# Rescheduling of the filler work around the state chain in the mixer: diagonal-block inversion steps, and the order of the last outputs against the output projection

A Trainium2 kernel in Tile, reviewed for correctness before it was run.

## The reference

~~~python
import math
import jax, jax.numpy as jnp
from jax import lax
import numpy as np
D_MODEL = 1024
BATCH = 1
SEQ = 2048
DEPTH = 1
N_MIXERS = 2
RMS_EPS = 1e-6
DN_HEAD_DIM = 128
DN_HEADS = D_MODEL // DN_HEAD_DIM
DN_WIDTH = DN_HEADS * DN_HEAD_DIM
DN_CONV = 4
DN_CHUNK = 64
DN_IN = 4 * DN_WIDTH + 2 * DN_HEADS
SWA_HEAD_DIM = 64
SWA_HEADS = D_MODEL // SWA_HEAD_DIM
SWA_KV_HEADS = SWA_HEADS // 8
SWA_GROUP = SWA_HEADS // SWA_KV_HEADS
SWA_QKV = (SWA_HEADS + 2 * SWA_KV_HEADS) * SWA_HEAD_DIM
WINDOW = 128
SWA_BLOCK = WINDOW
NUM_BUCKETS = 32
MAX_DISTANCE = 128
D_FF = 4 * D_MODEL
N_DN_LAYERS = (DEPTH + N_MIXERS - 1) // N_MIXERS
N_SWA_LAYERS = DEPTH // N_MIXERS
kernel_name = 'hybrid_gdn_swa_sink_t5_sqrelu'
def rms_norm(x, w):
    xf = x.astype(jnp.float32)
    y = xf * lax.rsqrt(jnp.mean(xf * xf, axis=-1, keepdims=True) + RMS_EPS)
    return (y * w.astype(jnp.float32)).astype(x.dtype)
def l2_normalize(t):
    return t * lax.rsqrt(jnp.sum(t * t, axis=-1, keepdims=True) + RMS_EPS)
def causal_depthwise_conv(x, w):
    k = w.shape[0]
    return lax.conv_general_dilated(
        x, w[:, None, :].astype(x.dtype), window_strides=(1,), padding=[(k - 1, 0)],
        dimension_numbers=('NWC', 'WIO', 'NWC'), feature_group_count=x.shape[-1])
def chunk_gated_delta_rule(q, k, v, beta, g):
    B, S, H, DK = q.shape
    DV = v.shape[-1]
    C = DN_CHUNK
    N = S // C
    def to_chunks(t):
        return t.reshape(B, N, C, H, -1).transpose(0, 3, 1, 2, 4)
    q = to_chunks(q) * (DK ** -0.5)
    k = to_chunks(k)
    v = to_chunks(v)
    beta = beta.reshape(B, N, C, H).transpose(0, 3, 1, 2)
    gc = jnp.cumsum(g.reshape(B, N, C, H).transpose(0, 3, 1, 2), axis=-1)
    causal = jnp.tril(jnp.ones((C, C), dtype=bool))
    strict = jnp.tril(jnp.ones((C, C), dtype=bool), -1)
    decay = jnp.exp(jnp.where(causal, gc[..., :, None] - gc[..., None, :], -jnp.inf))
    k_beta = k * beta[..., None]
    lower = jnp.where(strict, jnp.einsum('bhnid,bhnjd->bhnij', k_beta, k) * decay, 0.0)
    eye = jnp.eye(C, dtype=jnp.float32)
    rhs = jnp.concatenate([v * beta[..., None], k_beta * jnp.exp(gc)[..., None]], axis=-1)
    sol = lax.linalg.triangular_solve(lower + eye, rhs, left_side=True, lower=True, unit_diagonal=True)
    u, w = sol[..., :DV], sol[..., DV:]
    attn = jnp.einsum('bhnid,bhnjd->bhnij', q, k) * decay
    q_dec = q * jnp.exp(gc)[..., None]
    k_dec = k * jnp.exp(gc[..., -1:] - gc)[..., None]
    g_last = jnp.exp(gc[..., -1])
    xs = tuple(jnp.moveaxis(t, 2, 0) for t in (q_dec, k_dec, u, w, attn, g_last))
    def step(state, inp):
        q_c, k_c, u_c, w_c, a_c, gl = inp
        v_new = u_c - jnp.einsum('bhck,bhkv->bhcv', w_c, state)
        o_c = jnp.einsum('bhck,bhkv->bhcv', q_c, state) + jnp.einsum('bhij,bhjv->bhiv', a_c, v_new)
        state = state * gl[..., None, None] + jnp.einsum('bhck,bhcv->bhkv', k_c, v_new)
        return state, o_c
    s0 = jnp.zeros((B, H, DK, DV), jnp.float32)
    _, o = lax.scan(step, s0, xs)
    return o.transpose(1, 0, 3, 2, 4).reshape(B, S, H, DV)
def gated_deltanet(h, w_in, conv_w, a_log, dt_bias, norm_w, w_out):
    B, S, _ = h.shape
    proj = h @ w_in
    qkv = jax.nn.silu(causal_depthwise_conv(proj[..., :3 * DN_WIDTH], conv_w))
    z = proj[..., 3 * DN_WIDTH:4 * DN_WIDTH]
    b = proj[..., 4 * DN_WIDTH:4 * DN_WIDTH + DN_HEADS]
    a = proj[..., 4 * DN_WIDTH + DN_HEADS:]
    q, k, v = jnp.split(qkv.astype(jnp.float32), 3, axis=-1)
    q = l2_normalize(q.reshape(B, S, DN_HEADS, DN_HEAD_DIM))
    k = l2_normalize(k.reshape(B, S, DN_HEADS, DN_HEAD_DIM))
    v = v.reshape(B, S, DN_HEADS, DN_HEAD_DIM)
    beta = jax.nn.sigmoid(b.astype(jnp.float32))
    g = -jnp.exp(a_log.astype(jnp.float32)) * jax.nn.softplus(a.astype(jnp.float32) + dt_bias.astype(jnp.float32))
    o = chunk_gated_delta_rule(q, k, v, beta, g)
    zf = z.reshape(B, S, DN_HEADS, DN_HEAD_DIM).astype(jnp.float32)
    o = o * lax.rsqrt(jnp.mean(o * o, axis=-1, keepdims=True) + RMS_EPS) * norm_w.astype(jnp.float32) * jax.nn.silu(zf)
    return o.reshape(B, S, DN_WIDTH).astype(h.dtype) @ w_out
def t5_causal_bucket(dist):
    n = jnp.maximum(dist, 0)
    max_exact = NUM_BUCKETS // 2
    large = max_exact + (jnp.log(jnp.maximum(n, 1).astype(jnp.float32) / max_exact)
                         / math.log(MAX_DISTANCE / max_exact) * (NUM_BUCKETS - max_exact)).astype(jnp.int32)
    large = jnp.minimum(large, NUM_BUCKETS - 1)
    return jnp.where(n < max_exact, n, large)
def sliding_window_sink_attention(h, w_qkv, b_qkv, sinks, w_out, b_out, rel_bias):
    B, S, _ = h.shape
    NB = S // SWA_BLOCK
    qkv = h @ w_qkv + b_qkv
    q = qkv[..., :SWA_HEADS * SWA_HEAD_DIM].reshape(B, NB, SWA_BLOCK, SWA_KV_HEADS, SWA_GROUP, SWA_HEAD_DIM)
    k = qkv[..., SWA_HEADS * SWA_HEAD_DIM:(SWA_HEADS + SWA_KV_HEADS) * SWA_HEAD_DIM]
    v = qkv[..., (SWA_HEADS + SWA_KV_HEADS) * SWA_HEAD_DIM:]
    k = k.reshape(B, NB, SWA_BLOCK, SWA_KV_HEADS, SWA_HEAD_DIM)
    v = v.reshape(B, NB, SWA_BLOCK, SWA_KV_HEADS, SWA_HEAD_DIM)
    pad = ((0, 0), (1, 0), (0, 0), (0, 0), (0, 0))
    kk = jnp.concatenate([jnp.pad(k[:, :-1], pad), k], axis=2)
    vv = jnp.concatenate([jnp.pad(v[:, :-1], pad), v], axis=2)
    logits = jnp.einsum('bnqhgd,bnkhd->bnhgqk', q, kk).astype(jnp.float32) * (SWA_HEAD_DIM ** -0.5)
    qi = jnp.arange(SWA_BLOCK)[:, None]
    kj = jnp.arange(2 * SWA_BLOCK)[None, :]
    dist = qi + SWA_BLOCK - kj
    bias = rel_bias[t5_causal_bucket(dist)].astype(jnp.float32)
    bias = bias.transpose(2, 0, 1).reshape(SWA_KV_HEADS, SWA_GROUP, SWA_BLOCK, 2 * SWA_BLOCK)
    key_pos = jnp.arange(NB)[:, None] * SWA_BLOCK - SWA_BLOCK + kj
    valid = ((dist >= 0) & (dist < WINDOW))[None] & (key_pos >= 0)[:, None, :]
    logits = jnp.where(valid[None, :, None, None], logits + bias, -jnp.inf)
    sink = sinks.astype(jnp.float32).reshape(SWA_KV_HEADS, SWA_GROUP)[None, None, :, :, None, None]
    m = jnp.maximum(jnp.max(logits, axis=-1, keepdims=True), sink)
    p = jnp.exp(logits - m)
    p = p / (jnp.sum(p, axis=-1, keepdims=True) + jnp.exp(sink - m))
    out = jnp.einsum('bnhgqk,bnkhd->bnqhgd', p.astype(vv.dtype), vv)
    out = out.reshape(B, S, SWA_HEADS * SWA_HEAD_DIM)
    return out @ w_out + b_out
def squared_relu_mlp(h, w_up, w_down):
    return jnp.square(jax.nn.relu(h @ w_up)) @ w_down
def setup_inputs(seed: int = 0) -> dict:
    key = jax.random.key(seed)
    ks = jax.random.split(key, 18)
    f32 = jnp.float32
    def nrm(k, shape, scale):
        return jax.random.normal(k, shape, f32) * scale
    x = nrm(ks[0], (BATCH, SEQ, D_MODEL), 1.0)
    norm_mix = 1.0 + nrm(ks[1], (DEPTH, D_MODEL), 0.02)
    norm_mlp = 1.0 + nrm(ks[2], (DEPTH, D_MODEL), 0.02)
    norm_final = 1.0 + nrm(ks[3], (D_MODEL,), 0.02)
    dn_w_in = nrm(ks[4], (N_DN_LAYERS, D_MODEL, DN_IN), D_MODEL ** -0.5)
    dn_conv_w = nrm(ks[5], (N_DN_LAYERS, DN_CONV, 3 * DN_WIDTH), DN_CONV ** -0.5)
    dn_a_log = jnp.log(jax.random.uniform(ks[6], (N_DN_LAYERS, DN_HEADS), f32, 1.0, 16.0))
    dt = jnp.exp(jax.random.uniform(ks[7], (N_DN_LAYERS, DN_HEADS), f32, math.log(1e-3), math.log(1e-1)))
    dn_dt_bias = dt + jnp.log(-jnp.expm1(-dt))
    dn_norm_w = 1.0 + nrm(ks[8], (N_DN_LAYERS, DN_HEAD_DIM), 0.02)
    dn_w_out = nrm(ks[9], (N_DN_LAYERS, DN_WIDTH, D_MODEL), DN_WIDTH ** -0.5)
    swa_w_qkv = nrm(ks[10], (N_SWA_LAYERS, D_MODEL, SWA_QKV), D_MODEL ** -0.5)
    swa_b_qkv = nrm(ks[11], (N_SWA_LAYERS, SWA_QKV), 0.02)
    swa_sinks = nrm(ks[12], (N_SWA_LAYERS, SWA_HEADS), 0.5)
    swa_w_out = nrm(ks[13], (N_SWA_LAYERS, SWA_HEADS * SWA_HEAD_DIM, D_MODEL), (SWA_HEADS * SWA_HEAD_DIM) ** -0.5)
    swa_b_out = nrm(ks[14], (N_SWA_LAYERS, D_MODEL), 0.02)
    rel_bias = nrm(ks[15], (NUM_BUCKETS, SWA_HEADS), 0.5)
    mlp_w_up = nrm(ks[16], (DEPTH, D_MODEL, D_FF), D_MODEL ** -0.5)
    mlp_w_down = nrm(ks[17], (DEPTH, D_FF, D_MODEL), D_FF ** -0.5)
    return {'x': x, 'norm_mix': norm_mix, 'norm_mlp': norm_mlp, 'norm_final': norm_final,
            'dn_w_in': dn_w_in, 'dn_conv_w': dn_conv_w, 'dn_a_log': dn_a_log, 'dn_dt_bias': dn_dt_bias,
            'dn_norm_w': dn_norm_w, 'dn_w_out': dn_w_out,
            'swa_w_qkv': swa_w_qkv, 'swa_b_qkv': swa_b_qkv, 'swa_sinks': swa_sinks,
            'swa_w_out': swa_w_out, 'swa_b_out': swa_b_out, 'rel_bias': rel_bias,
            'mlp_w_up': mlp_w_up, 'mlp_w_down': mlp_w_down}
def reference(x, norm_mix, norm_mlp, norm_final, dn_w_in, dn_conv_w, dn_a_log, dn_dt_bias, dn_norm_w,
              dn_w_out, swa_w_qkv, swa_b_qkv, swa_sinks, swa_w_out, swa_b_out, rel_bias,
              mlp_w_up, mlp_w_down):
    for i in range(DEPTH):
        h = rms_norm(x, norm_mix[i])
        j = i // N_MIXERS
        if i % N_MIXERS == 0:
            y = gated_deltanet(h, dn_w_in[j], dn_conv_w[j], dn_a_log[j], dn_dt_bias[j], dn_norm_w[j], dn_w_out[j])
        else:
            y = sliding_window_sink_attention(h, swa_w_qkv[j], swa_b_qkv[j], swa_sinks[j], swa_w_out[j],
                                              swa_b_out[j], rel_bias)
        x = x + y
        x = x + squared_relu_mlp(rms_norm(x, norm_mlp[i]), mlp_w_up[i], mlp_w_down[i])
    return rms_norm(x, norm_final)
_drawn_inputs = setup_inputs
def setup_inputs(seed=0):
    import zlib
    import numpy as np
    out = dict(_drawn_inputs(seed))
    spreads = {}
    factors = {'norm_mix': 2.88, 'norm_mlp': 9.692, 'norm_final': 9.054, 'dn_norm_w': 4.8}
    for name, (base, spread) in spreads.items():
        noise = np.random.default_rng([zlib.crc32(name.encode()), seed]).standard_normal(out[name].shape)
        drawn = base * np.exp(spread * noise) if base else spread * noise
        out[name] = __import__('jax').numpy.asarray(drawn.astype(out[name].dtype))
    for name, factor in factors.items():
        out[name] = (out[name] * factor).astype(out[name].dtype)
    return out
~~~

## The kernel before

This version passed the check below.

~~~python
from contextlib import ExitStack
import concourse.bass as bass
import concourse.tile as tile
from concourse import mybir
from concourse._compat import with_exitstack
F32 = mybir.dt.float32
F32R = mybir.dt.float32r
I32 = mybir.dt.int32
AF = mybir.ActivationFunctionType
ALU = mybir.AluOpType
MULT, ADD, SUB = ALU.mult, ALU.add, ALU.subtract
PSUM = bass.MemoryType.PSUM
DRAM = bass.MemoryType.DRAM
P = 128
D = 1024
KS = D // P
NH = 8
TB = 1024
NT = TB // P
HB = 512
HT = HB // P
HP = 2
NC = HP * HT
DFF = 4096
FT = 2
EPS = 1e-6
NEG = -1e30
@with_exitstack
def tile_kernel(ctx: ExitStack, tc: tile.TileContext, x, w_in, w_out, w_up, w_down, n_mlp, n_fin, consts, out):
    nc = tc.nc
    T = x.shape[0]
    nblk = T // TB
    pe, act, dve, pool, sp = nc.tensor, nc.scalar, nc.vector, nc.gpsimd, nc.sync
    cp = ctx.enter_context(tc.tile_pool(name="cp", bufs=1))
    hp = ctx.enter_context(tc.tile_pool(name="hp", bufs=2))
    wp = ctx.enter_context(tc.tile_pool(name="wp", bufs=3))
    sm = ctx.enter_context(tc.tile_pool(name="sm", bufs=2))
    dp = ctx.enter_context(tc.tile_pool(name="dp", bufs=1, space=DRAM))
    pp = ctx.enter_context(tc.tile_pool(name="pp", bufs=3, space=PSUM))
    cst = cp.tile([P, 777], F32, name="cst")
    ident, tri, e0, stk = cst[:, 0:128], cst[:, 128:256], cst[:, 256:512], cst[0:32, 512:528]
    nmix, cw, dnw = cst[:, 528:536], cst[:, 536:632], cst[:, 632:633]
    alog, dtb, wba_raw = cst[:, 633:641], cst[:, 641:649], cst[:, 649:777].rearrange("p (k c) -> p k c", k=KS)
    mhalf = cp.tile([P, 1], F32, name="mhalf")
    pool.memset(mhalf, -0.5)
    ones = cp.tile([P, P], F32, name="ones")
    pool.memset(ones, 1.0)
    phalf = cp.tile([P, 8], F32, name="phalf")
    pool.memset(phalf, 0.5)
    dnwh = cp.tile([P, 1], F32, name="dnwh")
    nexpa = cp.tile([P, NH], F32, name="nexpa")
    wba = cp.tile([P, KS, 32], F32R, name="wba")
    def constants():
        dve.tensor_scalar_mul(dnwh, dnw, 0.5)
        act.activation(nexpa, alog, AF.Exp)
        dve.tensor_scalar_mul(nexpa, nexpa, -1.0)
        dve.tensor_copy(wba[:, :, 0:16], wba_raw)
        dve.tensor_tensor(wba[:, :, 16:32], wba_raw, wba[:, :, 0:16].bitcast(F32), op=SUB)
    tail = cp.tile([P, 3 * NH, 3], F32, name="tail")
    pool.memset(tail, 0.0)
    S = []
    for h in range(NH):
        s = cp.tile([P, P], F32, name=f"S{h}")
        pool.memset(s, 0.0)
        S.append(s)
    o_d = dp.tile([NH, P, T], F32, name="o_d")
    x1_d = dp.tile([T, D], F32, name="x1_d")
    gc_d = dp.tile([2 * nblk, NH * HT, P], F32, name="gc_d")
    eg_d = dp.tile([2 * nblk, NH * HT, P], F32, name="eg_d")
    win_d = [[dp.tile([P, 2, D], F32, name=f"wi{p}_{h}") for h in range(NH)] for p in range(4)]
    wout_d = [dp.tile([P, 2, D], F32, name=f"wo{n}") for n in range(8)]
    banks = dict(pj=3, kq=3, po=2)
    def big(tag):
        return pp.tile([P, 512], F32, name=tag, tag=tag, bufs=banks[tag])
    def split(dst_h, dst_l, src):
        pool.tensor_scalar(dst_h, src, 1.0, 0.0, op0=MULT, op1=ADD)
        pool.tensor_tensor(dst_l, src, dst_h.bitcast(F32), op=SUB)
    def parts():
        w2 = wp.tile([P, 2, D], F32R, name="w2", tag="w2", bufs=3)
        return w2, w2[:, 0, :], w2[:, 1, :]
    def weights(src, f=1, keep=None):
        raw = wp.tile([P, D], F32, name="wr", tag="wr", bufs=2)
        sp.dma_start(raw if f == 1 else raw.rearrange("p (f c) -> p f c", f=f), src)
        w2, wh, wl = parts()
        split(wh, wl, raw)
        if keep is not None:
            sp.dma_start(keep, w2.bitcast(F32))
        return wh, wl
    def kept_weights(kept):
        w2, wh, wl = parts()
        sp.dma_start(w2.bitcast(F32), kept)
        return wh, wl
    def dense(ps, lhs, rhs, first=True, last=True):
        n = len(lhs)
        for i in range(n):
            (ah, al), (bh, bl) = lhs[i], rhs[i]
            pe.matmul(ps, ah, bh, start=first and i == 0, stop=False)
            pe.matmul(ps, al, bh, start=False, stop=False)
            pe.matmul(ps, ah, bl, start=False, stop=last and i == n - 1)
    def half_tiles():
        hh = hp.tile([P, KS, HB], F32R, name="hh", tag="hh")
        hl = hp.tile([P, KS, HB], F32R, name="hl", tag="hl")
        return hh, hl
    def rsqrt(y, m):
        n = m.shape[-1]
        h = sm.tile([P, n], F32, name="rh", tag=f"rh{n}")
        dve.tensor_scalar_mul(h, m, -0.5)
        dve.tensor_scalar(y.bitcast(I32), m.bitcast(I32), -0.5, float(0x5f3759df), op0=MULT, op1=ADD)
        for _ in range(3):
            t = sm.tile([P, n], F32, name="rt", tag=f"rt{n}")
            if n == 1:
                dve.tensor_scalar(t, y, y, h, op0=MULT, op1=MULT)
            else:
                dve.tensor_tensor(t, y, y, op=MULT)
                dve.tensor_tensor(t, t, h, op=MULT)
            dve.scalar_tensor_tensor(y, t, 1.5, y, op0=ADD, op1=MULT)
    def rstd_of(ssq, use_pool=False):
        n = ssq.shape[-1]
        m = sm.tile([P, n], F32, name="rm", tag=f"rm{n}")
        dve.tensor_scalar(m, ssq, 1.0 / D, EPS, op0=MULT, op1=ADD)
        r = sm.tile([P, n], F32, name="rst", tag=f"rst{n}", bufs=3)
        if use_pool:
            pool.tensor_tensor(r, m, mhalf, op=ALU.pow)
        else:
            rsqrt(r, m)
        return r
    def enter_first(ip, hh, hl):
        xs = [ip.tile([P, D], F32, name=f"x{i}") for i in range(HT)]
        xn = [ip.tile([P, D], F32, name=f"xn{i}") for i in range(HT)]
        for i in range(HT):
            sp.dma_start(xs[i], x[i * P:(i + 1) * P, :])
            if i == 1:
                sp.dma_start(cst, consts)
        for i in range(HT):
            ssq = sm.tile([P, 1], F32, name="ssq", tag="ssq", bufs=3)
            if i % 2:
                dve.scalar_tensor_tensor(xn[i], xs[i], 1.0, xs[i], op0=MULT, op1=MULT, accum_out=ssq)
            else:
                act.activation(xn[i], xs[i], AF.Square, accum_out=ssq)
            dve.tensor_scalar_mul(xn[i], xs[i], rstd_of(ssq, True))
        constants()
        for k in range(KS):
            ps = big(("kq", "pj", "po")[k % 3])
            for i in range(HT):
                pe.transpose(ps[:, i * P:(i + 1) * P], xn[i][:, k * P:(k + 1) * P], ident)
            act.activation(hh[:, k, :], ps, AF.Copy, scale=nmix[:, k:k + 1])
            dve.scalar_tensor_tensor(hl[:, k, :], ps, nmix[:, k:k + 1], hh[:, k, :].bitcast(F32),
                                     op0=MULT, op1=SUB)
    def norm_transpose(i, src, xn, wcol, hh, hl, tag):
        ssq = sm.tile([P, 1], F32, name="ssq", tag="ssq", bufs=3)
        act.activation(xn, src, AF.Square, accum_out=ssq)
        dve.tensor_scalar_mul(xn, src, rstd_of(ssq))
        yield
        ti = slice(i * P, (i + 1) * P)
        for k4 in range(0, KS, 4):
            ps = big(tag)
            for k in range(4):
                pe.transpose(ps[:, k * P:(k + 1) * P], xn[:, (k4 + k) * P:(k4 + k + 1) * P], ident)
            for k in range(4):
                src_, w = ps[:, k * P:(k + 1) * P], wcol[:, k4 + k:k4 + k + 1]
                act.activation(hh[:, k4 + k, ti], src_, AF.Copy, scale=w)
                dve.scalar_tensor_tensor(hl[:, k4 + k, ti], src_, w, hh[:, k4 + k, ti].bitcast(F32),
                                         op0=MULT, op1=SUB)
            yield
    def half_square(junk, d, ss, i, cs):
        q = cs.start // 512
        act.activation(junk, d, AF.Square, accum_out=ss[:, i % 2, q:q + 1])
    def norm_pair(i0, xs, ss, place, nb, hh, hl):
        ssq = sm.tile([P, 2], F32, name="ssq2", tag="ssq2")
        dve.tensor_reduce(ssq, ss, axis=mybir.AxisListType.X, op=ADD)
        r = rstd_of(ssq)
        for i in range(2):
            xn = place()
            dve.scalar_tensor_tensor(xn, xs[i], r[:, i:i + 1], nb, op0=MULT, op1=MULT)
            ti = slice((i0 + i) * P, (i0 + i + 1) * P)
            for k4 in range(0, KS, 4):
                ps = big("kq")
                for k in range(4):
                    pe.transpose(ps[:, k * P:(k + 1) * P], xn[:, (k4 + k) * P:(k4 + k + 1) * P], ident)
                p3 = ps.rearrange("p (k t) -> p k t", k=4)
                act.copy(hh[:, k4:k4 + 4, ti], p3)
                dve.tensor_tensor(hl[:, k4:k4 + 4, ti], p3, hh[:, k4:k4 + 4, ti].bitcast(F32), op=SUB)
    def squares():
        return [sm.tile([P, 2, 2], F32, name="ss", tag=f"ss{i}") for i in range(2)]
    def gates(ap, sb, hT, out):
        def g_(tag, bufs=1):
            return ap.tile([P, NH * HT], F32, name=tag, tag=tag, bufs=bufs)
        bat = ap.tile([32, HB], F32, name="bat", tag="scr", bufs=1)
        ps = big("po")
        for k in range(KS):
            for p in range(2):
                pe.matmul(ps[0:32, :], wba[:, k, :], hT[p][:, k, :],
                          start=k == 0 and p == 0, stop=k == KS - 1 and p == 1)
        act.copy(bat, ps[0:32, :])
        yield
        ps = big("po")
        for t in range(HT):
            pe.matmul(ps[:, t * 16:(t + 1) * 16], bat[:, t * P:(t + 1) * P], stk, start=True, stop=True)
        ba = ap.tile([P, HT, 16], F32, name="ba", tag="ba", bufs=1)
        dve.tensor_copy(ba.rearrange("p t c -> p (t c)"), ps[:, 0:HT * 16])
        b_v = ba[:, :, 0:8].rearrange("p t h -> p h t")
        a_v = ba[:, :, 8:16].rearrange("p t h -> p h t")
        def v3(a):
            return a.rearrange("p (h t) -> p h t", h=NH)
        beta, a, e, u, lnu, g = g_("beta", 2), g_("ga"), g_("ge"), g_("gu"), g_("gl"), g_("gg")
        act.activation(v3(beta), b_v, AF.Exp, scale=-1.0)
        dve.tensor_scalar_add(beta, beta, 1.0)
        dve.reciprocal(beta, beta)
        dve.tensor_tensor(v3(a), a_v, dtb.unsqueeze(2).to_broadcast([P, NH, HT]), op=ADD)
        dve.tensor_scalar(e, a, -1.0, 0.0, op0=MULT, op1=ADD)
        dve.tensor_tensor(e, e, a, op=ALU.min)
        act.activation(e, e, AF.Exp)
        dve.tensor_scalar_add(u, e, 2.0)
        dve.reciprocal(u, u)
        dve.tensor_tensor(u, u, e, op=MULT)
        dve.tensor_tensor(e, u, u, op=MULT)
        dve.tensor_scalar_mul(lnu, e, 1.0 / 15)
        for n in (13, 11, 9, 7, 5, 3):
            dve.scalar_tensor_tensor(lnu, lnu, 1.0 / n, e, op0=ADD, op1=MULT)
        dve.tensor_scalar(lnu, lnu, 1.0, 2.0, op0=ADD, op1=MULT)
        dve.tensor_tensor(lnu, lnu, u, op=MULT)
        dve.scalar_tensor_tensor(g, a, 0.0, lnu, op0=ALU.max, op1=ADD)
        dve.tensor_tensor(v3(g), v3(g), nexpa.unsqueeze(2).to_broadcast([P, NH, HT]), op=MULT)
        yield
        ps = big("po")
        n = NH * HT
        pe.matmul(ps[:, 0:n], tri, g, start=True, stop=True)
        pe.matmul(ps[:, n:2 * n], ones, g, start=True, stop=True)
        pe.matmul(ps[0:n, 256:384], g, tri, start=True, stop=True)
        gct = ap.tile([n, P], F32, name="gct", tag="gct", bufs=1)
        dve.tensor_copy(gct, ps[0:n, 256:384])
        act.dma_start(gc_d[sb], gct)
        egt_ = ap.tile([n, P], F32, name="egr", tag="egr", bufs=1)
        act.activation(egt_, gct, AF.Exp)
        act.dma_start(eg_d[sb], egt_)
        gc, gl = g_("ga"), g_("ge")
        dve.tensor_copy(gc, ps[:, 0:n])
        dve.tensor_copy(gl, ps[:, n:2 * n])
        ngc, neg, egl, egt = g_("ngc", 2), g_("neg", 2), g_("egl", 2), g_("egt", 2)
        dve.tensor_scalar_mul(ngc, gc, -1.0)
        dve.tensor_tensor(egl, gl, gc, op=SUB)
        act.activation(egl, egl, AF.Exp)
        act.activation(neg, gc, AF.Exp)
        act.activation(egt, gl, AF.Exp)
        dve.tensor_scalar_mul(neg, neg, -1.0)
        out.update(beta=beta, ngc=ngc, neg=neg, egl=egl, egt=egt)
        yield
    def project(hT, part, h, sb):
        wh, wl = weights(w_in[part, h], keep=win_d[part][h]) if sb == 0 else kept_weights(win_d[part][h])
        ps = big("pj")
        dense(ps, [(wh[:, k * P:(k + 1) * P], wl[:, k * P:(k + 1) * P]) for k in range(KS)],
              [(hT[0][:, k, :], hT[1][:, k, :]) for k in range(KS)])
        return ps
    def conv_part(ap, hT, part, h, dst, sb):
        f = part * NH + h
        raw = ap.tile([P, HB + 3], F32, name="raw", tag="raw")
        pool.tensor_copy(raw[:, 0:3], tail[:, f, :])
        ps = project(hT, part, h, sb)
        act.copy(raw[:, 3:HB + 3], ps)
        act.activation(dst, ps, AF.Copy, scale=cw[:, 4 * f + 3:4 * f + 4])
        pool.tensor_copy(tail[:, f, :], raw[:, HB:HB + 3])
        for k in range(3):
            dve.scalar_tensor_tensor(dst, raw[:, k:k + HB], cw[:, 4 * f + k:4 * f + k + 1], dst,
                                     op0=MULT, op1=ADD)
        th = raw[:, 0:HB]
        act.activation(th, dst, AF.Tanh, scale=0.5)
        dve.scalar_tensor_tensor(dst, th, 1.0, dst, op0=ADD, op1=MULT)
    def invert_diagonal(ap, u):
        R = 32 // NC
        mt = u["mt"]
        xc = ap.tile([P, 32, NC], F32, name="xc", tag="z", bufs=1)
        for b in range(4):
            r = slice(32 * b, 32 * b + 32)
            act.copy(xc[r], mt[r, :, 32 * b:32 * b + 32].rearrange("p t i -> p i t"))
        pr = wp.tile([P, 32, 32], F32, name="pr", tag="xt", bufs=4)
        dve.transpose(pr, xc.unsqueeze(2).to_broadcast([P, 32, R, NC]))
        pool.memset(pr.rearrange("p i j -> p (i j)")[:, 0:1024:33], 1.0)
        tt = ap.tile([P, NC, 32], F32, name="tt", tag="tt")
        pool.tensor_copy(tt.rearrange("p c j -> p (c j)"), e0)
        yield
        tmp = ap.tile([P, NC, 32], F32, name="tmp", tag="tmp", bufs=1)
        for i in range(1, 32):
            n = i // R + 1
            dve.tensor_tensor(tmp[:, 0:n, 0:i + 1], tt[:, 0:n, 0:i + 1],
                              pr[:, i, 0:i + 1].unsqueeze(1).to_broadcast([P, n, i + 1]), op=MULT)
            dve.tensor_reduce(tt[:, 0:n, i], tmp[:, 0:n, 0:i + 1], axis=mybir.AxisListType.X, op=ADD)
            if i % 2 or i > 16:
                yield
        u["tt"] = tt
    def invert(ap, mt, tt, uf, t64):
        R = 32 // NC
        tr = ap.tile([P, NC, R, NC], F32, name="tr", tag="z", bufs=1)
        dve.transpose(tr.rearrange("p c r t -> p (c r t)"), tt.rearrange("p c j -> p (c j)"))
        tcm = ap.tile([P, NC, 32], F32, name="tcm", tag="tcm", bufs=1)
        act.copy(tcm.rearrange("p t (c r) -> p c r t", c=NC), tr)
        uc = ap.tile([P, NC, 32], F32, name="uc", tag="uc", bufs=1)
        dve.transpose(uc.rearrange("p t j -> p (t j)"), tcm.rearrange("p t j -> p (t j)"))
        for b in range(4):
            r = slice(32 * b, 32 * b + 32)
            act.copy(uf[r, :, 32 * b:32 * b + 32], uc[r])
            if b < 2:
                act.copy(t64[r, :, 32 * b:32 * b + 32], tcm[r])
        yield
        def v(ps, r, n):
            return ps[r, 0:NC * n].rearrange("p (t j) -> p t j", t=NC)
        z = ap.tile([P, NC, 32], F32, name="z", tag="z", bufs=1)
        ps = big("kq")
        for a in (0, 2):
            ra, rd = slice(32 * a, 32 * a + 32), slice(32 * a + 32, 32 * a + 64)
            for t in range(NC):
                pe.matmul(ps[rd, t * 32:(t + 1) * 32], mt[ra, t, rd], tcm[ra, t, :], start=True, stop=True,
                          tile_position=(32 * a, 32 * a + 32))
            act.copy(z[rd], v(ps, rd, 32))
        yield
        ps = big("kq")
        for a in (0, 2):
            ra, rd = slice(32 * a, 32 * a + 32), slice(32 * a + 32, 32 * a + 64)
            for t in range(NC):
                pe.matmul(ps[ra, t * 32:(t + 1) * 32], z[rd, t, :], uc[rd, t, :], start=True, stop=True,
                          tile_position=(32 * a + 32, 32 * a))
                if a == 0:
                    pe.matmul(ps[rd, t * 32:(t + 1) * 32], uc[rd, t, :], z[rd, t, :], start=True, stop=True,
                              tile_position=(32, 32))
            act.copy(uf[ra, :, rd], v(ps, ra, 32))
            if a == 0:
                act.copy(t64[32:64, :, 0:32], v(ps, rd, 32))
        yield
        z2 = wp.tile([P, NC, 64], F32, name="z2", tag="xt", bufs=4)
        lo, hi = slice(0, 64), slice(64, 128)
        ps = big("kq")
        for t in range(NC):
            pe.matmul(ps[hi, t * 64:(t + 1) * 64], mt[lo, t, hi], t64[:, t, :], start=True, stop=True,
                      tile_position=(0, 64))
        act.copy(z2[hi], v(ps, hi, 64))
        yield
        ps = big("kq")
        for t in range(NC):
            pe.matmul(ps[lo, t * 64:(t + 1) * 64], z2[hi, t, :], uf[hi, t, hi], start=True,
                      stop=True, tile_position=(64, 0))
        act.copy(uf[lo, :, hi], v(ps, lo, 64))
    def sl(t):
        return slice(t * P, (t + 1) * P)
    def flat(a):
        return a.rearrange("p t i -> p (t i)")
    def head(ap, name, bufs=1):
        return ap.tile([P, NC, P], F32, name=name, tag=name, bufs=bufs)
    def row(ap, dram, name, sb, c0, bufs=1):
        r = head(ap, name, bufs)
        act.dma_start(flat(r), dram[sb, c0:c0 + NC, :].rearrange("t i -> (t i)").partition_broadcast(P))
        return r
    def prepare(ap, sb, h, gt):
        c0 = h * HT
        dt_ = row(ap, gc_d, "dt_", sb, c0, 2)
        pool.affine_select(dt_, dt_, [[0, NC], [1, P]], ALU.is_ge, NEG, base=0, channel_multiplier=-1)
        for t in range(NC):
            act.activation(dt_[:, t, :], dt_[:, t, :], AF.Exp, bias=gt["ngc"][:, c0 + t:c0 + t + 1])
        u = dict(dt=dt_, mt=head(ap, "mt", 2), beta=gt["beta"][:, c0:c0 + NC])
        for n, w, bufs in (("n2", 2 * NC, 3), ("rk", NC, 2), ("cc", NC, 3), ("ncc", NC, 1)):
            u[n] = sm.tile([P, w], F32, name=n, tag=n, bufs=bufs)
        return u
    def key_matrices(u, k2, j):
        cs = slice(j * HT, (j + 1) * HT)
        mt, cc, ncc, n2 = u["mt"], u["cc"][:, cs], u["ncc"][:, cs], u["n2"][:, cs]
        ps = big("kq")
        for t in range(HT):
            s = sl(j * HT + t)
            pe.matmul(ps[:, sl(t)], k2[:, s], k2[:, s], start=True, stop=True)
        for t in range(HT):
            dve.scalar_tensor_tensor(mt[:, j * HT + t, :], ps[:, sl(t)], 1.0, ident, op0=MULT, op1=MULT,
                                     accum_out=n2[:, t:t + 1])
        dve.tensor_scalar_add(n2, n2, 4.0 * EPS)
        dve.reciprocal(cc, n2)
        dve.tensor_tensor(cc, cc, u["beta"][:, cs], op=MULT)
        dve.tensor_scalar_mul(ncc, cc, -1.0)
        for t in range(HT):
            c = j * HT + t
            dve.scalar_tensor_tensor(mt[:, c, :], ps[:, sl(t)], ncc[:, t:t + 1], u["dt"][:, c, :],
                                     op0=MULT, op1=MULT)
    def key_norms(u):
        dve.tensor_scalar_mul(u["rk"], u["n2"][:, 0:NC], 0.25)
        pool.tensor_tensor(u["rk"], u["rk"], phalf[:, 0:NC], op=ALU.pow)
    def query_norms(ap, u, q2, j):
        ps = big("kq")
        sq = ap.tile([P, HB], F32, name="sq", tag="scr", bufs=1)
        act.activation(sq, q2[:, j * HB:(j + 1) * HB], AF.Square)
        for t in range(HT):
            pe.matmul(ps[:, t:t + 1], sq[:, sl(t)], ones[:, 0:1], start=True, stop=True)
        c = NC + j * HT
        dve.tensor_scalar_add(u["n2"][:, c:c + HT], ps[:, 0:HT], 4.0 * EPS)
    def prepare2(ap, sb, h, q2, k2, v2, gt, u, ub, t64):
        c0 = h * HT
        dt_, rk = u["dt"], u["rk"]
        yield from invert(ap, u["mt"], u["tt"], ub, t64)
        yield
        qe = row(ap, eg_d, "qe", sb, c0)
        (dve if c0 == NH * HT - NC and sb % 2 else pool).tensor_tensor(flat(qe), flat(qe), q2, op=MULT)
        kt, vt = head(ap, "kt"), head(ap, "vt")
        for dst, src, sc in ((vt, v2, lambda c: rk[:, c:c + 1]), (kt, k2, lambda c: gt["egl"][:, c0 + c:c0 + c + 1])):
            for hf in range(2):
                ps = big("po")
                for t in range(HT):
                    pe.transpose(ps[:, sl(t)], src[:, sl(hf * HT + t)], ident)
                for t in range(HT):
                    c = hf * HT + t
                    act.activation(dst[:, c, :], ps[:, sl(t)], AF.Copy, scale=sc(c))
        yield
        for hf in range(2):
            ps = big("kq")
            for t in range(HT):
                s = sl(hf * HT + t)
                pe.matmul(ps[:, sl(t)], k2[:, s], q2[:, s], start=True, stop=True)
            cs = slice(hf * HT, (hf + 1) * HT)
            dve.tensor_tensor(flat(dt_[:, cs, :]), ps, flat(dt_[:, cs, :]), op=MULT)
        u.update(ub=ub, qe=qe, kt=kt, vt=vt, at=dt_, k2=k2, gt=gt, c0=c0)
    def chain(ap, h0, u, fill):
        def col(name, c):
            return u["gt"][name][:, u["c0"] + c:u["c0"] + c + 1]
        po = [big("po") for _ in range(HP)]
        for t in range(HT):
            ts_ = slice(t * P, (t + 1) * P)
            cs = [j * HT + t for j in range(HP)]
            st = [S[h0 + j] for j in range(HP)]
            ys, vrs = [], []
            for j, c in enumerate(cs):
                ps = big("kq")
                pe.matmul(ps[:, 0:P], u["k2"][:, c * P:(c + 1) * P], st[j], start=True, stop=True)
                y = ap.tile([P, P], F32, name="y", tag="y")
                dve.scalar_tensor_tensor(y, ps[:, 0:P], col("neg", c), u["vt"][:, c, :], op0=MULT, op1=ADD)
                ys.append(y)
            fill(3)
            for j, c in enumerate(cs):
                pe.matmul(po[j][:, ts_], u["qe"][:, c, :], st[j], start=True, stop=False)
            for j, c in enumerate(cs):
                ps = big("kq")
                pe.matmul(ps[:, 0:P], u["ub"][:, c, :], ys[j], start=True, stop=True)
                vr = ap.tile([P, P], F32, name="vr", tag="vr")
                act.activation(vr, ps[:, 0:P], AF.Copy, scale=u["cc"][:, c:c + 1])
                vrs.append(vr)
            for j, c in enumerate(cs):
                ps = big("kq")
                pe.matmul(ps[:, 0:P], u["kt"][:, c, :], vrs[j], start=True, stop=True)
                dve.scalar_tensor_tensor(st[j], st[j], col("egt", c), ps[:, 0:P], op0=MULT, op1=ADD)
            fill(2)
            for j, c in enumerate(cs):
                pe.matmul(po[j][:, ts_], u["at"][:, c, :], vrs[j], start=False, stop=True)
        os_ = [ap.tile([P, HT, P], F32, name="o", tag="o") for _ in range(HP)]
        ms = sm.tile([P, NC], F32, name="ms", tag="ms")
        for j in range(HP):
            for t in range(HT):
                c = j * HT + t
                act.activation(os_[j][:, t, :], po[j][:, t * P:(t + 1) * P], AF.Square, accum_out=ms[:, c:c + 1])
        nq = sm.tile([P, NC], F32, name="nq", tag="nq")
        dve.tensor_scalar_mul(nq, u["n2"][:, NC:2 * NC], EPS * P)
        dve.scalar_tensor_tensor(nq, ms, 1.0 / P, nq, op0=MULT, op1=ADD)
        rq = sm.tile([P, NC], F32, name="rq", tag="rq")
        rsqrt(rq, nq)
        for j in range(HP):
            for t in range(HT):
                c = j * HT + t
                act.activation(os_[j][:, t, :], po[j][:, t * P:(t + 1) * P], AF.Copy, scale=rq[:, c:c + 1])
        return os_
    def gate(ap, hT, h, sb):
        z2 = ap.tile([P, HB], F32, name="z2s", tag="z2s", bufs=3)
        ps = project(hT, 3, h, sb)
        act.activation(z2, ps, AF.Tanh, scale=0.5)
        dve.scalar_tensor_tensor(z2, z2, 1.0, ps, op0=ADD, op1=MULT)
        return z2
    def finish(sb, h, o, z2):
        ps = big("kq")
        for t in range(HT):
            pe.transpose(ps[:, t * P:(t + 1) * P], o[:, t, :], ident)
        dve.scalar_tensor_tensor(z2, ps, dnwh[:, 0:1], z2, op0=MULT, op1=MULT)
        act.dma_start(o_d[h, :, sb * HB:(sb + 1) * HB], z2)
    def load_outputs(pool_, sb):
        oh, ol = half_tiles()
        for h in range(NH):
            orw = pool_.tile([P, HB], F32, name="orw", tag="raw", bufs=2)
            act.dma_start(orw, o_d[h, :, sb * HB:(sb + 1) * HB])
            act.copy(oh[:, h, :], orw)
            dve.tensor_tensor(ol[:, h, :], orw, oh[:, h, :].bitcast(F32), op=SUB)
        return oh, ol
    def split_out(n):
        cs, f2 = slice(n // 4 * 512, n // 4 * 512 + 512), n % 4
        weights(w_out[f2 * 256:(f2 + 1) * 256, cs].rearrange("(f p) c -> p f c", p=P), 2, wout_d[n])
    def out_project(oh, ol, dst, done=None):
        for n2 in range(2):
            cs = slice(n2 * 512, (n2 + 1) * 512)
            pss = [big(("pj", "po")[i // 2]) for i in range(HT)]
            for f2 in range(4):
                wh, wl = kept_weights(wout_d[4 * n2 + f2])
                ws = [(wh[:, f * 512:(f + 1) * 512], wl[:, f * 512:(f + 1) * 512]) for f in range(2)]
                for i in range(HT):
                    c = slice(i * P, (i + 1) * P)
                    dense(pss[i], [(oh[:, h, c], ol[:, h, c]) for h in range(2 * f2, 2 * f2 + 2)], ws,
                          f2 == 0, f2 == 3)
                    if f2 == 3:
                        d = dst(i, cs)
                        dve.tensor_tensor(d, pss[i], d, op=ADD)
                        if done:
                            done(i, cs, d)
                if f2 % 2:
                    yield
    def mixer(blk, hT):
        with tc.tile_pool(name="ap", bufs=2) as ap:
            ub = ap.tile([P, NC, P], F32, name="ub", bufs=1)
            pool.memset(ub, 0.0)
            t64 = ap.tile([64, NC, 64], F32, name="t64", bufs=1)
            pool.memset(t64, 0.0)
            prev, ready = None, []
            def finish_ready():
                for r in ready:
                    finish(*r)
                ready.clear()
            def wind_up(stages, rows_of, sb, h, hT, qkv, gt, u):
                def fill(n):
                    for _ in range(n):
                        next(rows_of, None)
                fill(1)
                z = [gate(ap, hT, h, sb)]
                for _ in stages:
                    pass
                z.append(gate(ap, hT, h + 1, sb))
                os_ = chain(ap, h, u, fill)
                return [(sb, h + j, os_[j], z[j]) for j in range(HP)]
            def stages_of(sb, h, hT, qkv, gt, u):
                return prepare2(ap, sb, h, *qkv, gt, u, ub, t64)
            gt, hT2 = None, half_tiles()
            for s in range(2):
                sb = 2 * blk + s
                for h in range(0, NH, HP):
                    qkv, n = [], 0
                    stages = stages_of(*prev) if prev is not None else iter(())
                    late = s == 0 and h == HP
                    if not late:
                        next(stages, None)
                    if s == 0:
                        xt = wp.tile([P, D], F32, name="xt", tag="xt", bufs=4)
                        r0 = (sb + 1) * HB + h // HP * P
                        sp.dma_start(xt, x[r0:r0 + P, :])
                        xt_steps = norm_transpose(
                            h // HP, xt, wp.tile([P, D], F32, name="xn", tag="xt", bufs=4), nmix, *hT2, "po")
                    for part in (1, 0, 2):
                        d = ap.tile([P, HP * HB], F32, name=f"c{part}", tag=f"c{part}")
                        qkv.append(d)
                        for j in range(HP):
                            conv_part(ap, hT, part, h + j, d[:, j * HB:(j + 1) * HB], sb)
                            n += 1
                            if s == 0 and n in (1, 2, 4):
                                next(xt_steps)
                            if late and n < 3:
                                for _ in range(12 * n):
                                    next(rows_of, None)
                            if not late or n > 1:
                                next(stages, None)
                            if s == 0 and h == 0 and n <= 3:
                                if n == 1:
                                    gt = {}
                                    g_steps = gates(ap, sb, hT, gt)
                                next(g_steps)
                            if n == 3:
                                u = prepare(ap, sb, h, gt)
                                key_matrices(u, qkv[0], 0)
                            if n == 4:
                                key_matrices(u, qkv[0], 1)
                                key_norms(u)
                                rows_of = invert_diagonal(ap, u)
                                finish_ready()
                            if blk == 0 and s == 1 and n in (2, 5):
                                split_out(h // HP * 2 + n // 5)
                            if n > 4:
                                query_norms(ap, u, qkv[1], n - 5)
                            if s == 0 and h == NH - HP and n >= 4:
                                if n == 4:
                                    gt2 = {}
                                    g_steps = gates(ap, sb + 1, hT2, gt2)
                                next(g_steps, None)
                    if prev is not None:
                        ready += wind_up(stages, rows_of, *prev)
                    if prev is not None:
                        for _ in rows_of:
                            pass
                    prev = sb, h, hT, (qkv[1], qkv[0], qkv[2]), gt, u
                if s == 0:
                    for _ in g_steps:
                        pass
                    hT, gt = hT2, gt2
            o0 = load_outputs(ap, 2 * blk)
            ready += wind_up(stages_of(*prev), iter(()), *prev)
            def rows(i):
                return slice(2 * blk * HB + i * P, 2 * blk * HB + (i + 1) * P)
            x0 = []
            for i in range(HT):
                x0.append(ap.tile([P, D], F32, name="x0h", tag=("c2", "c0")[i % 2]))
                sp.dma_start(x0[i], x[rows(i), :])
            ss = squares()
            def done(i, cs, d):
                act.dma_start(x1_d[rows(i), cs], d)
                half_square(ap.tile([P, 512], F32, name="sq", tag="scr", bufs=1), d, ss[i // 2], i, cs)
            n = 0
            for _ in out_project(*o0, lambda i, cs: x0[i][:, cs], done):
                n += 1
                if n == 2:
                    finish_ready()
                    o1 = load_outputs(ap, 2 * blk + 1)
                    nb = ap.tile([P, D], F32, name="nb", tag="vt", bufs=1)
                    sp.dma_start(nb, n_mlp.to_broadcast([P, D]))
            h2 = half_tiles()
            for i in range(0, HT, 2):
                norm_pair(i, x0[i:i + 2], ss[i // 2], lambda: ap.tile([P, D], F32, name="xn", tag="c1"), nb, *h2)
            x1 = []
            for i in range(HT):
                x1.append(wp.tile([P, D], F32, name="x1h", tag="xt", bufs=4))
                r0 = (2 * blk + 1) * HB + i * P
                sp.dma_start(x1[i], x[r0:r0 + P, :])
        return o1, x1, h2
    def mlp_block(blk, o1, x1b, h2a):
        with tc.tile_pool(name="xp", bufs=1) as xp:
            x1 = [xp.tile([P, D], F32, name=f"x1_{i}") for i in range(HT)] + x1b
            h2 = [h2a]
            with tc.tile_pool(name="mp", bufs=2) as mp:
                nb = mp.tile([P, D], F32, name="nb", tag="nfin", bufs=1)
                sp.dma_start(nb, n_mlp.to_broadcast([P, D]))
                ss = squares()
                def done(i, cs, d):
                    half_square(mp.tile([P, 512], F32, name="sq", tag="r"), d, ss[i // 2], i, cs)
                for _ in out_project(*o1, lambda i, cs: x1[HT + i][:, cs], done):
                    pass
                for i in range(HT):
                    r0 = blk * TB + i * P
                    sp.dma_start(x1[i], x1_d[r0:r0 + P, :])
                nfb = DFF // (P * FT)
                def up(fb):
                    us, ds, ws = [], [], []
                    for j in range(FT):
                        ws.append(weights(w_up[fb * FT + j]))
                        us.append([mp.tile([P, TB], F32R, name=n, tag=n, bufs=2 * FT) for n in ("uh", "ul")])
                    def part(j, hf):
                        (wh, wl), (uh, ul), (hh, hl) = ws[j], us[j], h2[hf]
                        hs = slice(hf * HB, (hf + 1) * HB)
                        ps = big("pj")
                        dense(ps, [(wh[:, k * P:(k + 1) * P], wl[:, k * P:(k + 1) * P]) for k in range(KS)],
                              [(hh[:, k, :], hl[:, k, :]) for k in range(KS)])
                        r = mp.tile([P, HB], F32, name="r", tag="r")
                        act.activation(r, ps, AF.Relu)
                        act.activation(r, r, AF.Square)
                        act.copy(uh[:, hs], r)
                        dve.tensor_tensor(ul[:, hs], r, uh[:, hs].bitcast(F32), op=SUB)
                    if fb == 0:
                        for j in range(FT):
                            part(j, 0)
                        h2.append(half_tiles())
                        for i in range(0, HT, 2):
                            norm_pair(i, x1[HT + i:HT + i + 2], ss[i // 2],
                                      lambda: mp.tile([P, D], F32, name="xn", tag="dh", bufs=3), nb, *h2[1])
                        for j in range(FT):
                            part(j, 1)
                    else:
                        for j in range(FT):
                            for hf in range(2):
                                part(j, hf)
                    for j in range(FT):
                        ft = fb * FT + j
                        raw = wp.tile([P, D], F32, name="wr", tag="wr", bufs=2)
                        sp.dma_start(raw, w_down[ft * P:(ft + 1) * P, :])
                        if fb == nfb - 1 and j == FT - 1:
                            _, dh, dl = parts()
                        else:
                            dh, dl = [mp.tile([P, D], F32R, name=n, tag=n, bufs=3) for n in ("dh", "dl")]
                        split(dh, dl, raw)
                        ds.append((dh, dl))
                    return us, ds
                def down(us, ds, last, after=None):
                    if last:
                        nfin = mp.tile([P, D], F32, name="nfin", tag="nfin", bufs=1)
                        sp.dma_start(nfin, n_fin.to_broadcast([P, D]))
                    for i in range(NT):
                        if last:
                            ssq = sm.tile([P, 2], F32, name="ssqf", tag="ssqf")
                        for nh in range(2):
                            ps = big("kq")
                            hs = slice(nh * 512, (nh + 1) * 512)
                            dense(ps, [(uh[:, i * P:(i + 1) * P], ul[:, i * P:(i + 1) * P]) for uh, ul in us],
                                  [(dh[:, hs], dl[:, hs]) for dh, dl in ds])
                            dst = x1[i][:, hs]
                            dve.tensor_tensor(dst, ps, dst, op=ADD)
                            if last:
                                y = mp.tile([P, HB], F32, name="yo", tag="r")
                                act.activation(y, dst, AF.Square, accum_out=ssq[:, nh:nh + 1])
                        if last:
                            m = sm.tile([P, 1], F32, name="mf", tag="mf")
                            dve.tensor_tensor(m, ssq[:, 0:1], ssq[:, 1:2], op=ADD)
                            r = rstd_of(m, True)
                            r0 = blk * TB + i * P
                            for nh in range(2):
                                hs = slice(nh * 512, (nh + 1) * 512)
                                dve.scalar_tensor_tensor(x1[i][:, hs], x1[i][:, hs], r, nfin[:, hs],
                                                         op0=MULT, op1=MULT)
                                (sp, act)[nh].dma_start(out[r0:r0 + P, hs], x1[i][:, hs])
                        if after:
                            after(i)
                prev, hT = None, None
                for fb in range(nfb):
                    cur = up(fb)
                    after = None
                    if fb == nfb - 1 and blk + 1 < nblk:
                        hT = half_tiles()
                        after = first_half(blk + 1, hT)
                    if prev is not None:
                        down(*prev, False, after)
                    prev = cur
                down(*prev, True)
                return hT
    def first_half(blk, hT):
        xs = {}
        def load(i):
            xs[i] = wp.tile([P, D], F32, name="xt", tag="wr", bufs=2)
            r0 = blk * TB + i * P
            sp.dma_start(xs[i], x[r0:r0 + P, :])
        load(0)
        load(1)
        def step(n):
            if n % 2:
                i = n // 2
                for _ in norm_transpose(i, xs[i], wp.tile([P, D], F32, name="xn", tag="w2", bufs=3), nmix, *hT, "pj"):
                    pass
                if i + 2 < HT:
                    load(i + 2)
        return step
    hT = half_tiles()
    with tc.tile_pool(name="ip", bufs=1) as ip:
        enter_first(ip, *hT)
    for blk in range(nblk):
        hT = mlp_block(blk, *mixer(blk, hT))
def layouts(x, norm_mix, norm_mlp, norm_final, dn_w_in, dn_conv_w, dn_a_log, dn_dt_bias, dn_norm_w, dn_w_out,
            mlp_w_up, mlp_w_down):
    import numpy as np
    w = np.asarray(dn_w_in)[0]
    seq = x.shape[1]
    cst = np.zeros((P, 777), np.float32)
    cst[:, 0:128] = np.eye(P)
    cst[:, 128:256] = np.triu(np.ones((P, P)))
    for p in range(P):
        for c in range(NT):
            cst[p, 256 + 32 * c + 4 * c + (p % 32) // NT] = 1.0
    for i in range(16):
        cst[i, 512 + i] = cst[16 + i, 512 + i] = 1.0
    cst[:, 528:536] = np.asarray(norm_mix)[0].reshape(KS, P).T
    cst[:, 536:632] = np.asarray(dn_conv_w)[0].reshape(4, 3 * NH, P).transpose(2, 1, 0).reshape(P, 3 * NH * 4)
    cst[:, 632] = np.asarray(dn_norm_w).reshape(P)
    cst[:, 633:641] = np.asarray(dn_a_log).reshape(1, NH)
    cst[:, 641:649] = np.asarray(dn_dt_bias).reshape(1, NH)
    cst[:, 649:777] = w[:, 4 * D:].reshape(KS, P, 16).transpose(1, 0, 2).reshape(P, KS * 16)
    return dict(
        x=np.asarray(x).reshape(seq, D),
        w_in=w[:, :4 * D].reshape(KS, P, 4, NH, P).transpose(2, 3, 1, 0, 4).reshape(4, NH, P, D),
        w_out=np.asarray(dn_w_out)[0],
        w_up=np.asarray(mlp_w_up)[0].reshape(KS, P, DFF // P, P).transpose(2, 1, 0, 3).reshape(DFF // P, P, D),
        w_down=np.asarray(mlp_w_down)[0],
        n_mlp=np.asarray(norm_mlp)[0].reshape(1, D),
        n_fin=np.asarray(norm_final).reshape(1, D),
        consts=cst,
    )
NAMES = ["x", "norm_mix", "norm_mlp", "norm_final", "dn_w_in", "dn_conv_w", "dn_a_log", "dn_dt_bias", "dn_norm_w",
         "dn_w_out", "mlp_w_up", "mlp_w_down"]
def kernel(**inputs):
    import numpy as np
    import concourse.bacc as bacc
    from concourse.bass_utils import run_bass_kernel_spmd
    nc = bacc.Bacc("TRN2", target_bir_lowering=False, num_devices=1)
    shape = np.asarray(inputs["x"]).shape
    arrays, args = {}, {}
    for name, a in layouts(**{n: inputs[n] for n in NAMES}).items():
        a = np.ascontiguousarray(a)
        arrays[f"in_{name}"] = a
        args[name] = nc.dram_tensor(f"in_{name}", a.shape, mybir.dt.from_np(a.dtype), kind="ExternalInput").ap()
    args["out"] = nc.dram_tensor("out_0", (shape[0] * shape[1], D), F32, kind="ExternalOutput").ap()
    with tile.TileContext(nc) as tc:
        tile_kernel(tc, **args)
    r = run_bass_kernel_spmd(nc, [arrays], core_ids=[0])
    return np.asarray(r.results[0]["out_0"]).reshape(shape)
~~~

## The change

The change moves part of the row-by-row inversion of the 32x32 diagonal blocks forward. Seven of its steps now run beside the last two convolution parts, and the steps inside `chain` are redistributed from 3+2 to 4+1 per tile, so that none remain afterwards. `dense` now returns its last matmul and `out_project` yields that instruction. The mixer uses it with `tc.issue_after` to queue the closing transposes of the last heads behind the first column half of the output projection, which keeps TensorE on dense matmuls while those heads' epilogue completes.

~~~diff
--- before.py
+++ after.py
@@ -95,9 +95,10 @@
         for i in range(n):
             (ah, al), (bh, bl) = lhs[i], rhs[i]
             pe.matmul(ps, ah, bh, start=first and i == 0, stop=False)
             pe.matmul(ps, al, bh, start=False, stop=False)
-            pe.matmul(ps, ah, bl, start=False, stop=last and i == n - 1)
+            mm = pe.matmul(ps, ah, bl, start=False, stop=last and i == n - 1)
+        return mm
     def half_tiles():
         hh = hp.tile([P, KS, HB], F32R, name="hh", tag="hh")
         hl = hp.tile([P, KS, HB], F32R, name="hl", tag="hl")
         return hh, hl
@@ -426,9 +427,9 @@
                 pe.matmul(ps[:, 0:P], u["k2"][:, c * P:(c + 1) * P], st[j], start=True, stop=True)
                 y = ap.tile([P, P], F32, name="y", tag="y")
                 dve.scalar_tensor_tensor(y, ps[:, 0:P], col("neg", c), u["vt"][:, c, :], op0=MULT, op1=ADD)
                 ys.append(y)
-            fill(3)
+            fill(4)
             for j, c in enumerate(cs):
                 pe.matmul(po[j][:, ts_], u["qe"][:, c, :], st[j], start=True, stop=False)
             for j, c in enumerate(cs):
                 ps = big("kq")
@@ -439,9 +440,9 @@
             for j, c in enumerate(cs):
                 ps = big("kq")
                 pe.matmul(ps[:, 0:P], u["kt"][:, c, :], vrs[j], start=True, stop=True)
                 dve.scalar_tensor_tensor(st[j], st[j], col("egt", c), ps[:, 0:P], op0=MULT, op1=ADD)
-            fill(2)
+            fill(1)
             for j, c in enumerate(cs):
                 pe.matmul(po[j][:, ts_], u["at"][:, c, :], vrs[j], start=False, stop=True)
         os_ = [ap.tile([P, HT, P], F32, name="o", tag="o") for _ in range(HP)]
         ms = sm.tile([P, NC], F32, name="ms", tag="ms")
@@ -490,17 +491,17 @@
                 wh, wl = kept_weights(wout_d[4 * n2 + f2])
                 ws = [(wh[:, f * 512:(f + 1) * 512], wl[:, f * 512:(f + 1) * 512]) for f in range(2)]
                 for i in range(HT):
                     c = slice(i * P, (i + 1) * P)
-                    dense(pss[i], [(oh[:, h, c], ol[:, h, c]) for h in range(2 * f2, 2 * f2 + 2)], ws,
-                          f2 == 0, f2 == 3)
+                    mm = dense(pss[i], [(oh[:, h, c], ol[:, h, c]) for h in range(2 * f2, 2 * f2 + 2)], ws,
+                               f2 == 0, f2 == 3)
                     if f2 == 3:
                         d = dst(i, cs)
                         dve.tensor_tensor(d, pss[i], d, op=ADD)
                         if done:
                             done(i, cs, d)
                 if f2 % 2:
-                    yield
+                    yield mm.ins
     def mixer(blk, hT):
         with tc.tile_pool(name="ap", bufs=2) as ap:
             ub = ap.tile([P, NC, P], F32, name="ub", bufs=1)
             pool.memset(ub, 0.0)
@@ -514,9 +515,8 @@
             def wind_up(stages, rows_of, sb, h, hT, qkv, gt, u):
                 def fill(n):
                     for _ in range(n):
                         next(rows_of, None)
-                fill(1)
                 z = [gate(ap, hT, h, sb)]
                 for _ in stages:
                     pass
                 z.append(gate(ap, hT, h + 1, sb))
@@ -567,8 +567,10 @@
                                 finish_ready()
                             if blk == 0 and s == 1 and n in (2, 5):
                                 split_out(h // HP * 2 + n // 5)
                             if n > 4:
+                                for _ in range((1, 6)[n - 5]):
+                                    next(rows_of)
                                 query_norms(ap, u, qkv[1], n - 5)
                             if s == 0 and h == NH - HP and n >= 4:
                                 if n == 4:
                                     gt2 = {}
@@ -596,12 +598,13 @@
             def done(i, cs, d):
                 act.dma_start(x1_d[rows(i), cs], d)
                 half_square(ap.tile([P, 512], F32, name="sq", tag="scr", bufs=1), d, ss[i // 2], i, cs)
             n = 0
-            for _ in out_project(*o0, lambda i, cs: x0[i][:, cs], done):
+            for mm in out_project(*o0, lambda i, cs: x0[i][:, cs], done):
                 n += 1
                 if n == 2:
-                    finish_ready()
+                    with tc.issue_after(mm):
+                        finish_ready()
                     o1 = load_outputs(ap, 2 * blk + 1)
                     nb = ap.tile([P, D], F32, name="nb", tag="vt", bufs=1)
                     sp.dma_start(nb, n_mlp.to_broadcast([P, D]))
             h2 = half_tiles()
~~~

## The check

The check is the build for the chip, then a run in the instruction-level simulator with its race detector on. The run must end, and the outputs must be finite and agree with the reference within bounds. The ways it can end:

A. it passes
B. a data race: two accesses to the same memory (SBUF, PSUM or DRAM) that nothing orders, a PSUM bank conflict among them
C. a semaphore race: a wait that different increments can meet, or an increment or clear that is not ordered with a wait and can change what the wait sees
D. deadlock or hang: instructions wait on each other for ever, whether the build finds the cycle, the simulator stops, or the run times out
E. NaN or inf turns up in an output or on the way
F. wrong values: finite, but they differ from the reference by more than the check allows
G. a read of memory that was never written or still holds another tile's data, or an access out of bounds
H. the build refuses the kernel: no space, an operand or instruction that the hardware rules do not allow, or a check of the builder such as low-precision accumulation
I. the chip stops the program with an error

## The review, before the run

**Step counts of `invert_diagonal`.** It yields once after `tt` is set up, 16 times for odd `i` and 7 times for even `i` from 18 to 30. That is 24 yields, so 25 `next` calls finish it.
- The new code makes 1+6 = 7 calls, so the bare `next(rows_of)` cannot raise.
- `chain` makes 4·(4+1) = 20 more, 27 in total. `u["tt"]` is set before the next `invert`.
- The first unit gets 7 calls, then 12+24 in the late iteration before `next(stages)` at n=2. Safe.

**Tag `z` (one slot: `xc`, `tr`, `z`).** In a normal iteration the previous unit's `z` is last read by stage call 3 at n=2. In the late iteration that call falls at n=4. `xc` is now first written at n=5, after `next(stages, None)`. Safe.

**Tag `xt` (four slots).** At n=5 `xt` and `xn` are finished. In the late iteration `z2` and `pr` are live together, two of four. `pr` of unit 0 overlaps `xt` and `xn` of the next iteration, three of four. Safe.

**Tags `tt` (2) and `tmp` (1).** The old `tt` is last read in stage call 1, before the new one is written. `tmp` belongs to one generator at a time. Safe.

**Numerics and layouts.** No operand or formula changes. The accumulation flags in `dense` and `out_project` are as before.

**`issue_after` and the closing outputs.** This deserves the least trust. The edge makes every PE instruction traced in `finish_ready()` issue after `mm`. At `n == 2`, `mm` is the last matmul of `n2=0, f2=3, i=3`, which writes `pss[3]`, a `po` bank.

What `ready` holds at that point:
- In iteration s=1, h=6, `finish_ready()` runs at n=4. At the end of that iteration `wind_up` appends heads 4 and 5.
- After the loop, `ready += wind_up(stages_of(*prev), iter(()), *prev)` runs the chain of heads 6 and 7, with no `finish` in between.
- Four `o` tiles are therefore outstanding. `ap.tile([P, HT, P], F32, name="o", tag="o")` takes the pool default, `bufs=2`.

The old order survived because the transposes of heads 4 and 5, though traced late, were ready work and could be hoisted. Their `kq` tiles come after the chain's in order, and the chain's `kq` work does not need the new `o` tiles.

With the edge, the dependencies are:
1. The first write of `os_` for heads 6 and 7, the `AF.Square` activation, needs an `o` slot. Both slots belong to heads 4 and 5 until `pe.transpose(ps[...], o[:, t, :], ident)` in `finish` has read them.
2. Those transposes must now issue after `mm`.
3. `mm` accumulates into a `po` bank, and `banks` gives `po=2`. `pss = [big(("pj", "po")[i // 2]) ...]` takes both for i=2 and i=3.
4. Both `po` banks are held by the last `chain`'s `po = [big("po") for _ in range(HP)]`. They are freed only after the Square and Copy activations, which write `os_` of heads 6 and 7. That returns to step 1.

The cycle is o(6,7) → transposes(4,5) → `mm` → `po` → o(6,7). No reordering breaks it, since every link is a slot or an explicit edge. It occurs in the first block, whatever the data.

`z2s` is tight in the same way. It has three slots, and the gate tile of head 7 also waits for `finish` of head 4. That holds one `pj` bank, and the projection needs the other two, so `pj` alone would still fit.

**Data dependence of `mm` on `ready`.** `o0` reads only the first half, and its heads were all finished by s=1, h=2. There is no cycle through DRAM; the cycle is over slots and the explicit edge.

**Races.** The change adds no manual semaphore. Tile still orders the conflicting accesses in this kernel.

The scheduler should find no instruction able to proceed and report a deadlock at build.

Chances: A 6%, B 0.5%, C 0.5%, D 90%, E 0.3%, F 0.7%, G 0.5%, H 1.4%, I 0.1%.

Forecast: D

## The result

The version deadlocked.

~~~text
DeadlockException: Deadlock detected!
Tile wr_7482 (needed by I-7483, InstDMACopy from kernel.py::667) is waiting for a slot of tag 'wr' (without tag= or offset=, a tile's tag is its name) of pool 'wp' (bufs=2); all of that tag's slots are held by wr_7242, wr_7249.
Tile w2_6639 (needed by I-6640, InstDMACopy from kernel.py::91) is waiting for a slot of tag 'w2' (without tag= or offset=, a tile's tag is its name) of pool 'wp' (bufs=3); all of that tag's slots are held by w2_6561, w2_6587, w2_6613.
Tile z2s_6373 (needed by I-6401, InstActivation from kernel.py::466) is waiting for a slot of tag 'z2s' (without tag= or offset=, a tile's tag is its name) of pool 'ap' (bufs=3); all of that tag's slots are held by z2s_5931, z2s_5961, z2s_6209.
Tile po_6559 (needed by I-6575, InstMatmult from kernel.py::97) is waiting for a slot of tag 'po' (without tag= or offset=, a tile's tag is its name) of pool 'pp' (bufs=2); all of that tag's slots are held by po_6403, po_6404.
Tile xt_12054 (needed by I-12055, InstDMACopy from kernel.py::539) is waiting for a slot of tag 'xt' (without tag= or offset=, a tile's tag is its name) of pool 'wp' (bufs=4); all of that tag's slots are held by x1h_6975, x1h_6977, x1h_6979, x1h_6981.
Tile o_6509 (needed by I-6512, InstActivation from kernel.py::452) is waiting for a slot of tag 'o' (without tag= or offset=, a tile's tag is its name) of pool 'ap' (bufs=2); all of that tag's slots are held by o_6137, o_6138.
If the tiles on a line above must be live at the same time, raise bufs= for their tag or give some of them another tag.
  line 780, in kernel: with tile.TileContext(nc) as tc:
~~~

## The repair

A later version passed the same check. Against the failing version:

~~~diff
--- before.py
+++ after.py
@@ -602,7 +602,7 @@
             for mm in out_project(*o0, lambda i, cs: x0[i][:, cs], done):
                 n += 1
                 if n == 2:
-                    with tc.issue_after(mm):
+                    if True:
                         finish_ready()
                     o1 = load_outputs(ap, 2 * blk + 1)
                     nb = ap.tile([P, D], F32, name="nb", tag="vt", bufs=1)
~~~

## Why

**The fault.** The cause is the added edge:

`with tc.issue_after(mm):`
`    finish_ready()`

It makes the TensorE instructions traced in `finish_ready()`, the `pe.transpose(ps[:, t * P:(t + 1) * P], o[:, t, :], ident)` of each `finish`, issue after `mm`. At `n == 2`, `mm` is the last matmul of the first column half: `n2=0`, `f2=3`, `i=3`.

**Code order at the end of a block.**
1. The last loop trip (s=1, h=6) ends with `wind_up` for heads 4 and 5. Its two `o` tiles go into `ready` unread.
2. After the loop, `ready += wind_up(stages_of(*prev), iter(()), *prev)` runs heads 6 and 7. Its `chain` takes both `po` banks, then needs two more `o` tiles. Tag `o` has the pool default of 2 slots.
3. `out_project` allocates `pss`: two `pj` banks, then two `po` banks.
4. `finish_ready()` comes last and is the only reader of the `o` tiles from step 1.

**The cycle, against the message.**
- `o_6509` is needed at line 452, the Square in `chain`. Its slots are held by `o_6137` and `o_6138`, the tiles of heads 4 and 5, which only the transposes of step 4 release.
- Those transposes wait for `mm`.
- `po_6559` is `pss[2]`. From `w2_6561`, one DMA (I-6562) and twelve matmuls for i=0 and i=1 (6563 to 6574) put the first matmul of i=2 at I-6575, the instruction named. Its slots are held by `po_6403` and `po_6404`, the banks of the chain of heads 6 and 7.
- The chain frees those banks only after the Square and Copy activations that write its `o` tiles. That is `o_6509` again.

**The other lines follow from this.** The `w2` tiles are 26 numbers apart, so `w2_6561`, `w2_6587` and `w2_6613` belong to f2 = 0, 1, 2. They stay held because the matmuls of i=2 and i=3 cannot run. `w2_6639`, for f2=3, is therefore a second reason why `mm` cannot issue. `z2s_6373` is head 7's gate, waiting for a tile that `finish` of head 4 would free. The `wr` line is the `w_down` load in `up`. The `xt` line is the next block's load, which places the cycle in the first block.

**Why the version before passed.** `finish_ready()` stood at the same place, but its transposes were ready work and could run before the output projection. The two `o` slots sufficed only because of that freedom.

**The repair.** Replacing `with tc.issue_after(mm):` by `if True:` removes the edge from the transposes to `mm`, and with it the cycle. That is a cure of the deadlock, at the price of the ordering the change set out to impose. The value that `yield mm.ins` hands out becomes unused. The seven early inversion steps, the `fill(4)`/`fill(1)` split and the dropped `fill(1)` all stay in the version that passed, so they do not cause the failure by themselves, and the cycle contains none of them.

**Not settled.** Four slots for `o` might keep the edge legal. The tile takes 2 KiB per partition, so that costs 4 KiB more; whether it fits, and whether another cycle then appears, is not run. Nothing shown says what the edge would have gained in time.

## On a chip

Nothing reaches the chip, because the build refuses the schedule. If the same order were built by hand with semaphores, the engines would wait on each other for ever; the Trainium skill's "Debugging Trainium Hangs" lists an unsatisfiable set of waits as a cause of kernel hangs. That this program would hang there is reasoned from the code and is not run.

## The review in hindsight

The forecast was right, and the deciding step was the four-link chain ending in "The cycle is o(6,7) → transposes(4,5) → `mm` → `po` → o(6,7)." It came from counting what `ready` holds at the point of the edge, four `o` tiles against the default of two, and then asking which banks `mm` itself needs. The tool names the same two tags with the same holders.

The review also saw that head 7's `z2s` tile waits for `finish` of head 4, and judged that this alone would not close a cycle. The message lists that waiter, and it fits as a consequence. The remark that the old order lived on hoisting is consistent with the repair, which changes nothing but the edge.

One smaller link was not mentioned: `w2` has three slots, and the weights for f2=3 cannot load while the f2 = 0, 1, 2 tiles are held. This blocks `mm` a second time but is not needed for the cycle.

## What to carry to other kernels

When an ordering edge is added to delay work, list every tile that the delayed instructions release, and count those tiles against their `bufs` at that point of the trace. Then list what the instruction at the other end of the edge needs, PSUM banks and weight slots included, and follow each holder back. Work that is traced late may have been safe only because the scheduler was free to run it early; an edge takes that freedom away even when no data dependence is violated.
